# A change to a kernel

A Trainium2 kernel in Tile. Each change is traced through the code before it is run; then its result is given, and at the end why.

## The inputs

From the reference program:

~~~python
D_MODEL = 1024
BATCH = 1
SEQ = 2048
DEPTH = 1
DEC_BATCH = 8
DEC_SEQ = 16
PAST_LEN = 1024
CHUNK = 64
MIX_WIDTH = D_MODEL
RET_WIDTH = MIX_WIDTH // 2
RET_HEADS = 4
RET_HEAD_DIM = RET_WIDTH // RET_HEADS
SSM_WIDTH = MIX_WIDTH - RET_WIDTH
SSM_GROUP = 16
SSM_GROUPS = SSM_WIDTH // SSM_GROUP
SSM_STATE = 64
IN_WIDTH = 4 * RET_WIDTH + 2 * SSM_WIDTH
ROPE_BASE = 10000.0
EPS = 1e-6
DT_MIN = 1e-3
DT_MAX = 1e-1
LAMBDA_RE_MAX = -1e-4
kernel_name = "retnet_s5_parallel_heads_stream_step"
_first_inputs = setup_inputs
_narrow_inputs = setup_inputs
~~~

The reference program's inputs, by name, type and shape:

~~~text
x_prompt: float32 [1, 2048, 1024]
x_sample: float32 [8, 16, 1024]
state_ret: float32 [1, 8, 4, 128, 128]
state_ssm_re: float32 [1, 8, 32, 64]
state_ssm_im: float32 [1, 8, 32, 64]
norm_g: float32 [1, 1024]
w_in: float32 [1, 1024, 3072]
ret_norm_g: float32 [1, 4, 128]
ssm_lambda_re: float32 [1, 32, 64]
ssm_lambda_im: float32 [1, 32, 64]
ssm_log_step: float32 [1, 32]
ssm_b_re: float32 [1, 32, 64, 16]
ssm_b_im: float32 [1, 32, 64, 16]
ssm_c_re: float32 [1, 32, 16, 64]
ssm_c_im: float32 [1, 32, 16, 64]
ssm_d: float32 [1, 512]
w_glu: float32 [1, 512, 512]
b_glu: float32 [1, 512]
w_out: float32 [1, 1024, 1024]
final_norm_g: float32 [1024]
~~~

## The kernel

This version passes the check below. Parts that the changes do not touch are left out, as marked.

~~~python
import math
from contextlib import ExitStack
import numpy as np
import concourse.bass as bass
import concourse.tile as tile
from concourse import mybir
from concourse._compat import with_exitstack
F32 = mybir.dt.float32
F32R = mybir.dt.float32r
BF16 = mybir.dt.bfloat16
F16 = mybir.dt.float16
I32 = mybir.dt.int32
AF = mybir.ActivationFunctionType
OP = mybir.AluOpType
PSUM = bass.MemoryType.PSUM
DRAM = bass.MemoryType.DRAM
D = 1024
NK = 8
NH = 4
EPS = 1e-6
NCOL = 281
CW = 128 * 2 + 24 + NCOL + 16
HS = 1024.0
GAM = [1.0 - 2.0 ** (-5.0 - h) for h in range(NH)]
def host_constants():
# ... lines 26 to 33 left out
        sc = 128.0 ** -0.5
# ... lines 35 to 47 left out
    pos = np.concatenate([np.arange(2048), np.tile(1024 + np.arange(16), 8)]).astype(np.float32)
# ... lines 49 to 52 left out
def kernel_body(ctx: ExitStack, tc: tile.TileContext, eye, cst, rot, x_prompt, x_sample, state_ret,
# ... lines 54 to 59 left out
    V = nc.vector
    G = nc.gpsimd
    mm = nc.tensor.matmul
    tr = nc.tensor.transpose
    def dap(t, off, ap):
        return bass.AP(tensor=t.tensor, offset=t.offset + off, ap=ap)
    def pool(name, bufs=1, st=ctx, **kw):
        return st.enter_context(tc.tile_pool(name=name, bufs=bufs, **kw))
    def right(name, st):
        return pool(name, st=st, side="right", reuse_waits="tile")
    dr = pool("dr", space=DRAM)
    ps = pool("ps", space=PSUM)
    per = pool("per")
    ctx.enter_context(tc.manual_schedule())
    def pbank(tag, name):
        return ps.tile([128, 512], F32, tag=tag, name=name, bufs=2 if tag in ("pj", "aux") else 1)
    ud = dr.tile([512, 8, NCOL], F32, name="ud")
    gd = dr.tile([512, 8, NCOL], F32, name="gd")
    yd = dr.tile([512, 8, 280], F32, name="yd")
    od = dr.tile([17, 128, NH, 2, 128], F16, name="od")
    td = dr.tile([32, 128, 128], F32, name="td")
    wd = dr.tile([16, 128, 4, 128], F32, name="wd")
    C = per.tile([128, CW], F32, name="C")
    ident = per.tile([128, 128], F32, name="ident")
# ... lines 84 to 87 left out
    half_ = per.tile([128, 3], F32, name="half_")
# ... lines 89 to 94 left out
    gcol = per.tile([128, 20], F32, name="gcol")
    ones = per.tile([128, 128], F32, name="ones")
    V.memset(ones, 1.0)
    ngT, rgT, bgT = gcol[:, 0:8], gcol[:, 8:12], gcol[:, 12:16]
    ng2 = per.tile([128, 8], F32, name="ng2")
    ex = per.tile([128, 64], F32, name="ex")
    EX, egc, hwg = ex[:, 0:8].bitcast(I32), ex[:, 8:9].bitcast(I32), ex[:, 9:10].bitcast(I32)
    alc, alz, syc, tsc, icc = ex[:, 16:20], ex[:, 20:21], ex[:, 21:22], ex[:, 22:23], ex[:, 23:24]
    YS = per.tile([128, 16], F32, name="YS")
    def xrow(t):
        src = x_prompt if t < 16 else x_sample
        return dap(src, (t * 128 * D) if t < 16 else 0, [[D, 128], [1, D]])
    def orow(t):
        src = y_prompt if t < 16 else y_sample
        return dap(src, (t * 128 * D) if t < 16 else 0, [[D, 128], [1, D]])
    def rsqrt_col(out, ss, eb, tmp):
        G.tensor_tensor(tmp, ss, eb, OP.add)
        G.tensor_tensor(out, tmp, nhalf, OP.pow)
    class Hn:
        def __init__(self, t):
            self.t = t
        def load(self):
            self.x = R(self.t).rearrange("p k l n -> p (k l n)").bitcast(F32)
            dma(self.x, xrow(self.t))
        def stat(self):
            s = xp.tile([128, 4], F32, tag="xs", name="xs", bufs=3)
            self.s = s
            j = Sst.rearrange("p h a e -> p (h a e)").bitcast(BF16)
            act(j, self.x, AF.Square, scale=1.0 / (32.0 * HS), accum_out=s[:, 0:1])
            rsqrt_col(s[:, 2:3], s[:, 0:1], epsh, s[:, 1:2])
        def norm(self):
            V.tensor_scalar(self.x, self.x, self.s[:, 2:3], None, OP.mult)
        def half(self, q, bank="aux"):
            p = pbank(bank, "hnps")
            for j in range(4):
                k = 4 * q + j
                tr(p[:, j * 128:(j + 1) * 128], self.x[:, k * 128:(k + 1) * 128], ident)
            rt = R(self.t)
            hh = rt[:, 4 * q:4 * q + 4, 0, :]
            pv = p.rearrange("p (k n) -> p k n", k=4)
            act(hh, pv, AF.Copy)
            V.tensor_tensor(rt[:, 4 * q:4 * q + 4, 1, :], pv, hh, OP.subtract)
    wr = pool("wr", bufs=3)
    nraw = [0]
    def rawtile():
        nraw[0] += 1
        i = (nraw[0] - 1) % 8
        pl = wr if i < 3 else wr2
        return pl.tile([128, 512], F32, tag="raw", name="raw")
    class Ws:
        def __init__(self, src, dst, scale, group):
            self.src, self.dst, self.scale, self.group = src, dst, scale, group
        def load(self):
            self.raw = rawtile()
            o = self.raw
            if len(self.src.ap) == 3:
                o = o.rearrange("p (a b) -> p a b", b=128)
            dma(o, self.src)
        def split(self):
            d = self.t = self.dst()
            sc = self.group.gs[:, self.scale:self.scale + 1]
            act(d[:, 0, :], self.raw, AF.Copy, scale=sc)
            V.scalar_tensor_tensor(d[:, 1, :], self.raw, sc, d[:, 0, :], op0=OP.mult, op1=OP.subtract)
    def square(raw, a, vec):
        j = wr.tile([128, 512], BF16, tag="wv" if vec else "wj", name="wj", bufs=1)
        if vec:
            V.scalar_tensor_tensor(j, raw, 1.0, raw, op0=OP.mult, op1=OP.mult, accum_out=a)
        else:
            act(j, raw, AF.Square, accum_out=a)
    class Group:
        def __init__(self, srcs, h_=None, dst=None, norm=True):
            self.n, self.norm = len(srcs), norm
            self.ws = [Ws(src, dst(k) if dst else wtile, k if norm else 0, self) for k, src in enumerate(srcs)]
            self.h = h_
            self.gs = None
        def square(self, k, vec=False):
            if self.gs is None:
                self.c = per.tile([128, 32], F32, tag="gc", name="gc", bufs=2)
                self.gs, self.ss = self.c[:, 0:8], self.c[:, 8:16]
            square(self.ws[k].raw, self.ss[:, k:k + 1], vec)
        def pre(self):
            if self.norm:
                V.tensor_tensor(self.ss, self.ss, ng2, OP.mult)
        def mat(self, bank="sc"):
            self.p = pbank(bank, "nps")
            mm(self.p[:, 0:self.n], ones, self.ss[:, 0:self.n], start=True, stop=True)
        def fin(self):
# ... lines 182 to 199 left out
            self.vs = per.tile([128, 4], F32, tag="hv", name="hv", bufs=2)
            V.tensor_scalar(self.vs, C[:, 256 + h_:272 + h_:4], self.inv, None, OP.mult)
            V.tensor_scalar(EX[:, h_:h_ + 1], eb[:, 0:1], -8.0, None, OP.add)
            V.tensor_scalar(alc[:, h_:h_ + 1].bitcast(I32), EX[:, h_:h_ + 1], 23, None, OP.logical_shift_left)
        def scale(self, bank="sc"):
            self.pre()
            self.mat(bank)
            self.fin()
    def pump(gen, n=1):
        for _ in range(n):
            if next(gen, None) is None:
                return
# ... lines 212 to 216 left out
    EB = pt_.tile([128, 16, 2, 32], F32, name="EB")
    EA = pt_.tile([128, 16, 2, 9], F32, name="EA")
    h0 = pt_.tile([128, 2, 128], F32, name="h0")
    R8 = pt_.tile([128, 16], F32, name="R8")
    finp = pt_.tile([128, 2, 16], F32, name="finp")
    fins = pt_.tile([128, 2, 8, 16], F32, name="fins")
    R1a = right("hna", ctx).tile([128, 9, NK, 2, 128], F16, name="R1a")
    ring = pool("ring", bufs=16, side="right")
    rots = right("rots", ctx).tile([128, 17, 128], F32, name="rots")
    tp = right("tp", ctx)
    wr2 = pool("wr2", bufs=5, side="right")
    R1b = right("hnb", stR).tile([128, 8, NK, 2, 128], F16, name="R1b")
    def R(t):
        return R1a[:, t] if t < 9 else R1b[:, t - 9]
    stP = ctx.enter_context(ExitStack())
    zf = pool("setup", st=stP).tile([128, 8112], F32, name="zf")
    class Carve:
        def __init__(self):
            self.off, self.named = 0, {}
# ... lines 236 to 256 left out
    wtile = lambda: ring.tile([128, 2, 512], F16, tag="w", name="w")
    chunks = [((0, 1), 0), ((2, 3), 33), ((4, 5), 65), ((6, 7, 8), 97), ((9, 10, 11, 12), 145), ((13, 14, 15, 16), 209)]
    hns = {t: Hn(t) for t in range(17)}
    def ug_group(gate):
        return Group([dap(w_in, k * 128 * 3072 + (2560 if gate else 2048), [[3072, 128], [1, 512]]) for k in range(NK)])
    def head_group(h_):
        return Group([dap(w_in, k * 128 * 3072 + h_ * 128, [[3072, 128], [512, 4], [1, 128]]) for k in range(NK)], h_)
# ... lines 264 to 266 left out
    Sst = tp.tile([128, 2, 2, 128], F32, name="Sst", bufs=1)
# ... lines 268 to 283 left out
    def warm_up(n, w):
        for _ in range(n):
            mm(pw[:, 0:128], w, w, start=True, stop=True)
    warm_up(13, warm)
    def idle(n):
        for _ in range(n):
            yield 1
# ... lines 291 to 295 left out
    def s5_loads():
        dma(L3[:, 0, :], dap(lam_re, 0, [[128, 16], [1, 128]]))
        dma(L3[:, 1, :], dap(lam_im, 0, [[128, 16], [1, 128]]))
        dma(ls, dap(log_step, 0, [[2, 16], [1, 2]]))
        dma(hst[:, 0, :], dap(state_ssm_re, 0, [[128, 128], [1, 128]]))
        dma(hst[:, 1, :], dap(state_ssm_im, 0, [[128, 128], [1, 128]]))
        for r, src in ((0, b_re), (1, b_im)):
            dma(Bm[:, r], dap(src, 0, [[16, 128], [2048, 16], [1, 16]]))
        for r, src in ((0, c_re), (1, c_im)):
            for blk in range(2):
                for e in range(2):
                    dma(cn[:, r, blk, e * 64:(e + 1) * 64],
                        dap(src, blk * 8 * 2048 + e * 1024, [[2048, 8], [64, 16], [1, 64]]))
    def s5_setup():
# ... lines 310 to 315 left out
        Z = sa("Z", [128, 12, 16])
        nz = [0]
        def z():
            nz[0] += 1
            return Z[:, nz[0] - 1, :]
# ... lines 321 to 330 left out
        Ct = zf[:, sa.named["Bm2"][0] + 512:sa.named["Bm2"][0] + 1024].rearrange("p (a b c) -> p a b c", a=2, b=16)
        pt = pbank("sc", "cps")
        for r in range(2):
            for blk in range(2):
# ... lines 335 to 337 left out
        WS = sa("WS", [128, 6, 192], share="ws")
        def exp_(out, x, n):
            M = 12582912.0 + 127.0
            t0, t1, t2, t3 = (WS[:, i, 0:n] for i in range(4))
            V.tensor_scalar(t0, x, -87.0, 88.0, OP.max, OP.min)
            V.tensor_scalar(t1, t0, 1.4426950408889634, M, OP.mult, OP.add)
            V.tensor_scalar(t2, t1, M, None, OP.subtract)
# ... lines 345 to 353 left out
        def powers(T, k):
            n = 1
            while n < k:
                e = min(2 * n, k)
                V.tensor_scalar(T[:, n:e, :], T[:, 0:e - n, :], 2.0 ** n, None, OP.mult)
                n = e
        dt = z()
        TH = sa("TH", [128, 12, 16])
        MG = sa("MG", [128, 4, 16])
# ... lines 363 to 370 left out
        CS = sa("CS", [128, 2, 12, 16])
# ... lines 372 to 374 left out
        t0, t1, t2, t3, kf, m = (WS[:, i, :] for i in range(6))
        cq, sq = kf, m
        V.tensor_scalar(kf, th, 2.0 / math.pi, M0, OP.mult, OP.add)
        V.tensor_scalar(kf, kf, M0, None, OP.subtract)
# ... lines 379 to 394 left out
        V.tensor_scalar(t2, t2, 1.0, None, OP.add)
        V.scalar_tensor_tensor(t0, m, -1.0, m, op0=OP.mult, op1=OP.max)
        yield 1
        V.tensor_scalar(cq, t0, -1.0, 1.0, OP.mult, OP.add)
        V.tensor_scalar(t0, t0, -1.0, 2.0, OP.mult, OP.add)
        V.tensor_tensor(sq, t0, m, OP.mult)
        yield 1
        V.tensor_tensor(cs, t2, cq, OP.mult)
        V.tensor_tensor(t0, t1, sq, OP.mult)
        V.tensor_tensor(sn, t2, sq, OP.mult)
        V.tensor_tensor(t3, t1, cq, OP.mult)
        V.tensor_tensor(cs, cs, t0, OP.subtract)
# ... lines 407 to 410 left out
        def cmul(o_re, o_im, a_re, a_im, b_re_, b_im_, shape):
# ... lines 412 to 415 left out
            def s(i):
                v = w[:, i, :n]
                if len(shape) == 3:
                    v = v.rearrange("p (a b) -> p a b", a=shape[1])
                return v
# ... lines 421 to 428 left out
        PW = sa("PW", [128, 2, 9, 16])
# ... lines 430 to 463 left out
        for b4 in range(8):
# ... lines 465 to 498 left out
            for q in range(2):
                g = g0 + q
                for r in range(2):
                    mm(kp[32 * q:32 * q + 32, 0:128], Bd[:, r, g, :], ct[:, r, q, 0:8, :].rearrange("p t c -> p (t c)"),
                       start=r == 0, stop=r == 1)
            ka = sa("ka", [64, 240], 2, share="ws")
            if b4 < 2:
                G.memset(ka[:, 0:112], 0.0)
# ... lines 507 to 527 left out
                    for r in range(2):
                        V.tensor_copy(E[:, :, r, n], CS[:, r, i, :])
                if 1 < n < nmax:
                    sh = [128, 16, n - 1]
                    ub = [CS[:, r, i, :, None].to_broadcast(sh) for r in range(2)]
                    yield from cmul(E[:, :, 0, n + 1:2 * n], E[:, :, 1, n + 1:2 * n], E[:, :, 0, 1:n], E[:, :, 1, 1:n], ub[0], ub[1], sh)
                yield 1
                n, i = 2 * n, i + 1
    s5_loads()
    for t in range(9, 17):
        hns[t].load()
    dma(C, cst)
    setup = s5_setup()
    p = pbank("st", "smps")
    tr(p[:, 0:8], smalls[0:8, 0, :], ident[:8, :8])
    hns[0].stat()
    gu.square(0)
    hns[0].norm()
    gu.square(2, True)
    gu.square(1)
    V.tensor_copy(ngT, p[:, 0:8])
    V.tensor_tensor(ng2, ngT, ngT, OP.mult)
    hns[0].half(0, "aux")
    gu.square(3, True)
    hns[0].half(1, "tr")
    warm_up(20, ones)
    hns[1].stat()
    gu.square(4)
    gu.square(5, True)
    hns[1].norm()
    gu.square(6)
    gu.square(7, True)
    gu.scale()
    hns[1].half(0, "aux")
    wu[0].split()
    hns[1].half(1, "tr")
    wu[1].split()
    def rest_smalls():
        p = pbank("st", "smps")
        tr(p[:, 0:4], smalls[0:4, 1, :], ident[:4, :4])
        tr(p[:, 4:8], smalls[0:4, 2, :], ident[:4, :4])
        tr(p[:64, 8:16], smalls[0:8, 3, 0:64], ident[:8, :8])
        V.tensor_copy(rgT, p[:, 0:4])
        V.tensor_scalar(bgT, p[:, 4:8], 0.5, None, OP.mult)
        V.tensor_copy(DT, p[:64, 8:16])
    DT = sa("DT", [64, 8])
    pend_store = []
    def flush_store(keep=0):
        while len(pend_store) > keep:
            pend_store.pop(0)()
    xh = [None]
    def ubuf(ci, cb, gate):
        if gate or ci % 2:
            return ubp.tile([128, 576], F32, tag="ub", name="ub", bufs=4)
        if cb % 2 == 0:
            xh[0] = xp.tile([128, D], F32, tag="x", name="xu", bufs=2)
        return xh[0][:, 512 * (cb % 2):512 * (cb % 2) + 512]
    def evac(ci, cb, grp, gate, pj):
        ts, i0 = chunks[ci]
        nt = len(ts)
        npr, o = nt * 16, 0
        W = nt * 16 + (1 if i0 == 0 else 0)
        if 16 in ts:
            npr, W = 48, 72
        elif i0 == 0:
            o = 1
        ub = ubuf(ci, cb, gate)[:, 0:W * 8].rearrange("p (s j) -> p s j", s=8)
        dst = gd if gate else ud
        if gate:
            ev = lambda o_, i_: act(o_, i_, AF.Silu, scale=grp.inv)
        elif cb % 2:
            ev = lambda o_, i_: act(o_, i_, AF.Copy, scale=grp.inv)
        else:
            ev = lambda o_, i_: V.tensor_scalar(o_, i_, grp.inv, None, OP.mult)
        if i0 == 0:
            V.memset(ub[:, :, 0:1], 0.0)
        if 16 in ts:
            V.memset(ub[:, :, 48:72].rearrange("p s (b h) -> p s b h", h=3)[:, :, :, 0:1], 0.0)
        ev(ub[:, :, o:o + npr].rearrange("p s j -> p j s"), pj[:, :npr * 8].rearrange("p (j s) -> p j s", s=8))
        if 16 in ts:
            for hf in range(2):
                ev(ub[:, :, 49 + hf:49 + hf + 22:3].rearrange("p s b -> p b s"),
                   pj[:, 384:512].rearrange("p (b h s) -> p b h s", h=2, s=8)[:, :, hf, :])
        pend_store.append(lambda: dma(dap(dst, cb * 128 * 8 * NCOL + i0, [[8 * NCOL, 128], [NCOL, 8], [1, W]]), ub))
    def ug_mm(o, w, k, cb, t0, nt):
        rr, q = (R1a, t0) if t0 < 9 else (R1b, t0 - 9)
        hh = rr[:, q:q + nt, k, 0, :]
        hl = rr[:, q:q + nt, k, 1, :]
        c = slice(cb * 128, (cb + 1) * 128)
        ov = o[:, :nt * 128].rearrange("p (t n) -> p t n", t=nt)
        mm(ov, w[:, 0, c], hh, start=k == 0, stop=False)
        mm(ov, w[:, 0, c], hl, start=False, stop=False)
        mm(ov, w[:, 1, c], hh, start=False, stop=k == NK - 1)
    class Step:
        def __init__(self, h_, t, grp):
            self.h, self.t, self.grp, self.ws = h_, t, grp, grp.ws
        def proj(self, k):
            if k == 0:
                self.pj = pbank("pj", "pj")
            rt = R(self.t)
            hh, hl = rt[:, k, 0, :], rt[:, k, 1, :]
            w = self.ws[k].t
            mm(self.pj, hh, w[:, 0, :], start=k == 0, stop=False)
            mm(self.pj, hh, w[:, 1, :], start=False, stop=False)
            mm(self.pj, hl, w[:, 0, :], start=False, stop=k == NK - 1)
        def r0(self):
# ... lines 634 to 636 left out
            st_ = rots[:, t, 64:128]
            inv, vs = self.grp.inv, self.grp.vs
            A = tp.tile([128, 2, 2, 64], F32, tag="A", name="A", bufs=1)
            Pm = tp.tile([128, 2, 2, 64], F32, tag="Pm", name="Pm", bufs=1)
# ... lines 641 to 643 left out
            self.rot = tp.tile([128, 2, 2, 64], F32, name="rot", bufs=3)
            for a in range(2):
                G.tensor_tensor(self.rot[:, :, a, :], A[:, :, a, :], Pm[:, :, 1 - a, :], OP.add if a else OP.subtract)
            self.vt = tp.tile([128, 128], F32, name="vt", bufs=2)
            i = 0 if t < 16 else 1
            act(self.vt, pj[:, 256:384], AF.Copy, scale=vs[:, i:i + 1])
            if t == 16:
                self.v2 = tp.tile([128, 2, 128], F32, name="v2", bufs=1)
                act(self.v2[:, 0, :], pj[:, 256:384], AF.Copy, scale=vs[:, 2:3])
                act(self.v2[:, 1, :], pj[:, 256:384], AF.Copy, scale=vs[:, 3:4])
            self.gg = tp.tile([128, 128], F32, name="gg", bufs=3)
            act(self.gg, pj[:, 384:512], AF.Silu, scale=inv)
        def r1(self):
            p = pbank("tr", "qkps")
            for q in range(2):
                tr(p[:, q * 128:(q + 1) * 128], self.rot[:, q].rearrange("p a d -> p (a d)"), ident)
            self.qkT = tp.tile([128, 2, 128], F32, name="qkT", bufs=2)
            act(self.qkT, p[:, 0:256].rearrange("p (q n) -> p q n", q=2), AF.Copy)
        def r1s(self):
            self.qm = tp.tile([128, 2, 128], F32, tag="Pm", name="qm", bufs=1)
            G.memset(self.qm, 0.0)
            for a in range(2):
                o, i = (z.rearrange("p (g b j) -> p g b j", g=4, b=2)[:, :, a, :] for z in (self.qm[:, a, :], self.qkT[:, 0, :]))
                act(o, i, AF.Copy)
        def r2(self):
            p = pbank("sc", "scps")
            mm(p[:, 0:128], self.qkT[:, 1, :], self.qkT[:, 0, :], start=True, stop=True)
            self.sm = tp.tile([128, 128], F32, tag="sm", name="sm", bufs=1)
            L = 128 if self.t < 16 else 16
            V.scalar_tensor_tensor(self.sm, p[:, 0:128], float(GAM[self.h] ** -L), cmask if self.t < 16 else smask,
                                   op0=OP.mult, op1=OP.mult)
        def stats(self, o):
            h_ = self.h
            s = tp.tile([128, 4], F32, name="ss", bufs=2)
            j = tp.tile([128, 128], BF16, name="sj", bufs=1)
            act(j, o, AF.Square, scale=128.0 ** -0.5, accum_out=s[:, 0:1])
            rsqrt_col(s[:, 2:3], s[:, 0:1], (ebp if self.t < 16 else ebs)[:, h_:h_ + 1], s[:, 1:2])
            self.on = tp.tile([128, 128], F32, name="on", bufs=1)
            V.scalar_tensor_tensor(self.on, o, s[:, 2:3], self.gg, op0=OP.mult, op1=OP.mult)
        def r3(self):
            h_, t = self.h, self.t
            po = pbank("o", "ops")[:, 0:128]
            pst = pbank("st", "stps")[:, 0:128]
            S0, S1 = Sst[:, h_ % 2, t % 2, :], Sst[:, h_ % 2, (t + 1) % 2, :]
            kr = self.rot[:, 1].rearrange("p a d -> p (a d)")
# ... lines 689 to 699 left out
        def r3s_load(self):
            self.Sb = tp.tile([128, 8, 128], F32, tag="Sb", name="Sb", bufs=1)
            dma(self.Sb, dap(state_ret, self.h * 16384, [[128, 128], [65536, 8], [1, 128]]))
        def r3s(self):
            h_ = self.h
            Sb = self.Sb
            po = pbank("o", "ops")
            mm(po[:, 0:128], self.sm, self.vt, start=True, stop=False)
            for b in range(2):
                for g in range(4):
                    r = slice(32 * g, 32 * g + 32)
                    mm(po[r, 0:128], self.qm[:, b, r], Sb[:, 2 * g + b, :], start=False, stop=b == 1)
            self.stats(po[:, 0:128])
        def states(self):
            Sb = self.Sb
            kr = self.rot[:, 1].rearrange("p a d -> p (a d)")
            pq = [pbank(b, "sst")[:, 0:256] for b in ("o", "st", "sc", "tr")]
            for q in range(4):
                r = slice(32 * q, 32 * q + 32)
                mm(pq[q], kr[r, :], self.v2[r].rearrange("p a e -> p (a e)"), start=True, stop=True)
            for q in range(4):
                sv = Sb[:, 2 * q:2 * q + 2, :]
                V.scalar_tensor_tensor(sv, sv, float(GAM[self.h] ** 16), pq[q].rearrange("p (b e) -> p b e", b=2),
                                       op0=OP.mult, op1=OP.add)
            dma(dap(rs_sample, self.h * 16384, [[128, 128], [65536, 8], [1, 128]]), Sb)
        def r4(self):
            a = alc[:, self.h:self.h + 1]
            oh = self.oh = tp.tile([128, 2, 128], F16, name="oh", bufs=2)
            act(oh[:, 0, :], self.on, AF.Copy, scale=a)
            V.scalar_tensor_tensor(oh[:, 1, :], self.on, a, oh[:, 0, :], op0=OP.mult, op1=OP.subtract)
        def st(self):
            dma(dap(od, self.t * 131072 + self.h * 256, [[1024, 128], [1, 256]]), self.oh.rearrange("p l n -> p (l n)"))
    stream, hooks = [], {}
    def hook(i, f):
        hooks.setdefault(max(int(i), 0), []).append(f)
    groups = []
    def add_group(grp, first, last):
        groups.append((grp, first, last))
    def add_ug(gate, grp):
        ws = grp.ws
        first = len(stream)
        for ci, (ts, _) in enumerate(chunks):
            t0, nt = ts[0], len(ts)
            if ci == 0 and not gate:
                banks = {}
                def slot(k, t0=t0, nt=nt, banks=banks):
                    if k == 0:
                        for cb, q in enumerate(("pj", "pj", "sc", "o")):
                            banks[cb] = pbank(q, "ups")
                    for cb in range(4):
                        ug_mm(banks[cb], ws[k].t, k, cb, t0, nt)
                for k in range(NK):
                    stream.append(lambda k=k, slot=slot: slot(k))
                for cb in range(4):
                    hook(len(stream) - 1, lambda cb=cb, ci=ci, banks=banks: evac(ci, cb, grp, gate, banks[cb]))
                hook(len(stream) + 3, flush_store)
                continue
            for cb in range(4):
                cur = {}
                def slot(k, cb=cb, t0=t0, nt=nt, cur=cur):
                    if k == 0:
                        cur[0] = pbank("pj", "ups")
                    ug_mm(cur[0], ws[k].t, k, cb, t0, nt)
                for k in range(NK):
                    stream.append(lambda k=k, slot=slot: slot(k))
                hook(len(stream) - 1, lambda cb=cb, ci=ci, cur=cur: evac(ci, cb, grp, gate, cur[0]))
                hook(len(stream) + 4, flush_store)
        add_group(grp, first, len(stream) - NK)
    seq = []
    def add_head(h_, tiles):
        grp = head_group(h_)
        first = len(stream)
        for t in tiles:
            st_ = Step(h_, t, grp)
            st_.at = len(stream)
            seq.append(st_)
            for k in range(NK):
                stream.append(lambda k=k, st_=st_: st_.proj(k))
        add_group(grp, first, len(stream) - NK)
    add_ug(False, gu)
    order = list(range(9)) + [16] + list(range(9, 16))
    add_head(0, order)
    add_ug(True, ug_group(True))
    for h_ in range(1, NH):
        add_head(h_, order)
    G0 = len(stream)
    SP0 = 290
    C1 = SP0 + 14
    PER = 34
    for s in seq:
        n = s.at
        hook(n + 7, s.r0)
        hook(n + 15, s.r1)
        hook(n + 18, s.r2)
        if s.t < 16:
            hook(n + 23, s.r3)
            hook(n + 28, s.r4)
            hook(n + 32, s.st)
        else:
            hook(n, s.r3s_load)
            hook(n + 16, s.r1s)
            hook(n + 22, s.r3s)
            hook(n + 28, s.states)
            hook(n + 30, s.r4)
            hook(n + 33, s.st)
    def prep(t, i, lat, gap=2):
        hn = hns[t]
        hook(i, hn.stat)
        hook(i + 4, hn.norm)
        hook(i + lat, lambda: hn.half(0))
        hook(i + lat + gap, lambda: hn.half(1))
    for k in range(2, NK):
        hook((0, 0, 1, 2, 3, 4)[k - 2], wu[k].split)
    for t, i, j in ((2, 0, 4), (3, 2, 6)):
        hook(i, hns[t].stat)
        hook(i + 1, hns[t].norm)
        hook(j, lambda t=t: hns[t].half(0))
        hook(j, lambda t=t: hns[t].half(1))
    hook(9, rest_smalls)
    for t, i, lat in ((4, 7, 10), (5, 12, 14), (6, 24, 22), (7, 32, 20), (8, 40, 20),
                      (9, 50, 18), (10, 58, 18), (11, 66, 18), (12, 76, 16), (13, 86, 20), (14, 96, 18), (15, 104, 18), (16, 112, 16)):
        prep(t, i, lat)
    for i in range(5):
        t, n = 4 * i, 1 if i == 4 else 4
        hook(64 + 14 * i, lambda t=t, n=n: dma(rots[:, t:t + n, :], dap(rot, t * 16384, [[128, 128], [16384, n], [1, 128]])))
    sp = [None]
    def s5(name, shape, dt=F32, bufs=1):
        return sp[0].tile(shape, dt, tag=name, name=name, bufs=bufs)
    class S5:
        def __init__(self, g):
            self.g = g
        def load_v(self):
            g = self.g
            x = xp.tile([128, D], F32, tag="x", name="uraw", bufs=2)
            self.ur = x[:, 0:2 * NCOL].rearrange("p (e n) -> p e n", e=2)
            self.vr = x[:, 2 * NCOL:2 * NCOL + 256].rearrange("p (e n) -> p e n", e=2)
            dma(self.vr, dap(wd, g * 65536, [[512, 128], [128, 2], [1, 128]]))
            for e in range(2):
                dma(self.ur[:, e, :], dap(ud, (2 * g + e) * 16 * 8 * NCOL, [[NCOL, 8], [8 * NCOL, 16], [1, NCOL]]))
        def load_y(self):
            g = self.g
            x = xp.tile([128, D], F32, tag="x", name="craw", bufs=2)
            self.cr = x[:, 0:512].rearrange("p (k n) -> p k n", k=4)
            dma(self.cr[:, 2:4, :], dap(wd, g * 65536 + 256, [[512, 128], [128, 2], [1, 128]]))
            for e in range(2):
                dma(self.cr[:, e, :], dap(td, (2 * g + e) * 2048, [[65536, 8], [128, 16], [1, 128]]))
        def split_u(self, l):
            if l == 0:
                self.U = s5("U5", [128, 2, 2, NCOL], F32R, 2)
                act(self.U[:, 0], self.ur, AF.Copy)
            else:
                V.tensor_tensor(self.U[:, 1], self.ur, self.U[:, 0].bitcast(F32), OP.subtract)
        def split_v(self, l):
            if l == 0:
                self.wv = s5("wv", [128, 2, 2, 128], F32R)
                act(self.wv[:, 0], self.vr, AF.Copy)
            else:
                V.tensor_tensor(self.wv[:, 1], self.vr, self.wv[:, 0].bitcast(F32), OP.subtract)
        def split_c(self, l):
            if l == 0:
                self.wc = s5("wc", [128, 2, 4, 128], F32R)
                act(self.wc[:, 0], self.cr, AF.Copy)
            else:
                V.tensor_tensor(self.wc[:, 1], self.cr, self.wc[:, 0].bitcast(F32), OP.subtract)
        def split_h(self, l):
            H, g = self.H, self.g
            if l == 0:
                self.hl = s5("hl", [128, 2, 2, NCOL], F32R)
                act(self.hl[:, 0], H, AF.Copy)
                G.tensor_copy(finp[:, :, g:g + 1], H[:, :, 256:257])
                for e in range(2):
                    G.tensor_copy(fins[:, e, :, g:g + 1], H[:, e, 259:281:3, None])
            else:
                V.tensor_tensor(self.hl[:, 1], H, self.hl[:, 0].bitcast(F32), OP.subtract)
        def tables(self, i):
# ... lines 875 to 878 left out
            E = self.E
# ... lines 880 to 901 left out
        def v(self):
            self.pv = [pbank("aux", "vps") for e in range(2)]
            for e in range(2):
                for i, (a, b) in enumerate(((0, 0), (0, 1), (1, 0))):
                    mm(self.pv[e][:, 0:280], self.wv[:, a, e, :], self.U[:, b, e, 1:NCOL], start=i == 0, stop=i == 2)
            self.Vs = s5("Vs", [128, 2, NCOL])[:, :, 0:280]
            for e in range(2):
                for r in range(2):
                    act(self.Vs[e * 64:(e + 1) * 64, r, :], self.pv[e][r * 64:(r + 1) * 64, 0:280], AF.Copy)
        def rot1(self, i):
            E = self.E
            if i == 0:
                self.t4 = [s5(f"q{j}", [128, NCOL]) for j in range(4)]
            v, e = ((0, 0), (1, 1), (1, 0), (0, 1))[i]
            V.tensor_tensor(self.t4[i][:, 1:], self.Vs[:, v, :], E[:, e, 1:], OP.mult)
        def rot2(self, i):
            t4 = self.t4
            if i == 0:
                self.Dv = s5("dh", [128, 2, NCOL])
                V.memset(self.Dv[:, :, 0:1], 0.0)
            Dv = self.Dv
            G.tensor_tensor(Dv[:, i, 1:], t4[2 * i][:, 1:], t4[2 * i + 1][:, 1:], OP.subtract if i else OP.add)
            G.tensor_copy(Dv[:, i, 257:280:3], h0[:, i, self.g::16])
        def scan(self, i):
            if i == 0:
                self.Gs = s5("Vs", [128, 2, NCOL])
            V.tensor_tensor_scan(self.Gs[:, i, :], self.Rm, self.Dv[:, i, :], 0.0, OP.mult, OP.add)
        def unrot(self, i):
            E, Gs = self.E, self.Gs
            if i == 0:
                self.t4 = [s5(f"q{j}", [128, NCOL]) for j in range(4)]
            t4 = self.t4
            V.tensor_tensor(t4[2 * i], Gs[:, 0, :], E[:, i, :], OP.mult)
            G.tensor_tensor(t4[2 * i + 1], Gs[:, 1, :], E[:, 1 - i, :], OP.mult)
        def states(self, i):
            t4 = self.t4
            if i == 0:
                self.H = s5("dh", [128, 2, NCOL])
            e, r = i // 2, i % 2
            q = slice(e * 64, (e + 1) * 64)
            V.tensor_tensor(self.H[r * 64:r * 64 + 64, e, :], t4[2 * r][q], t4[2 * r + 1][q], OP.add if r else OP.subtract)
        def y(self):
            self.py = [pbank("aux", "yps") for e in range(2)]
            for e in range(2):
                o = self.py[e][:, 0:280]
                for i, (a, b) in enumerate(((0, 0), (0, 1), (1, 0))):
                    mm(o, self.wc[:, a, e, :], self.U[:, b, e, 1:NCOL], start=i == 0, stop=False)
                for i, (a, b) in enumerate(((0, 0), (0, 1), (1, 0))):
                    mm(o, self.wc[:, a, 2 + e, :], self.hl[:, b, e, 0:280], start=False, stop=i == 2)
        def out(self):
            self.ys = ubp.tile([128, 576], F32, tag="ub", name="ysb", bufs=4)[:, 0:560].rearrange("p (e n) -> p e n", e=2)
            for e in range(2):
                act(self.ys[:, e, :], self.py[e][:, 0:280], AF.Copy)
        def gelu1(self):
            self.gw = s5("gw", [128, 2, 280])
            act(self.gw, self.ys, AF.Square, scale=0.044715 ** 0.5, accum_out=YS[:, self.g:self.g + 1])
        def gelu2(self):
            V.scalar_tensor_tensor(self.gw, self.gw, 1.0, self.ys, op0=OP.add, op1=OP.mult)
        def gelu3(self):
            act(self.gw, self.gw, AF.Tanh, scale=0.7978845608028654)
        def gelu4(self):
            V.scalar_tensor_tensor(self.ys, self.gw, 1.0, self.ys, op0=OP.add, op1=OP.mult)
        def store(self):
            for e in range(2):
                dma(dap(yd, (2 * self.g + e) * 16 * 8 * 280, [[280, 8], [8 * 280, 16], [1, 280]]), self.ys[:, e, :])
    gps = [S5(g) for g in range(16)]
    for g, q in enumerate(gps):
        n = C1 + PER * g
        hook(n - 18, q.load_v)
        hook(n + 3, q.load_y)
        for f, at in ((q.split_v, (-7, -5)), (q.split_u, (-6, -4)), (q.tables, (-2, 0, 2, 4, 6)), (q.rot1, (7, 8, 10, 12)),
                      (q.rot2, (14, 17)), (q.scan, (18, 20)), (q.unrot, (21, 23)), (q.states, (26, 27, 29, 31)),
                      (q.split_c, (28, 32)), (q.split_h, (33, 36))):
            for i, j in enumerate(at):
                hook(n + j, lambda f=f, i=i: f(i))
        hook(n + 5, q.v)
        hook(n + 45, q.y)
        hook(n + 45, q.out)
        hook(n + 47, q.gelu1)
        hook(n + 49, q.gelu2)
        hook(n + 52, q.gelu3)
        hook(n + 55, q.gelu4)
        hook(n + 58, q.store)
    S5END = C1 + PER * 15 + 60
    def ssm_states():
        pt = pbank("aux", "fps")
        for r in range(2):
            tr(pt[:16, r * 128:(r + 1) * 128], finp[:, r, :], ident)
        for r in range(2):
            tr(pt[:, 256 + r * 128:384 + r * 128], fins[:, r].rearrange("p b g -> p (b g)"), ident)
        so = s5("E5", [128, 2, NCOL]).rearrange("p r n -> p (r n)")[:, 0:512].rearrange("p (a b) -> p a b", a=4)
        act(so[:16, 0:2, :], pt[:16, 0:256].rearrange("p (r n) -> p r n", r=2), AF.Copy)
        act(so[:, 2:4, :], pt[:, 256:512].rearrange("p (r n) -> p r n", r=2), AF.Copy)
        for r, (dp, ds) in enumerate(((hre_prompt, hre_sample), (him_prompt, him_sample))):
            for e in range(2):
                dma(dap(dp, e * 64, [[128, 16], [1, 64]]), so[:16, e, r * 64:(r + 1) * 64])
                dma(dap(ds, e * 64, [[128, 128], [1, 64]]), so[:, 2 + e, r * 64:(r + 1) * 64])
    hook(S5END - 12, ssm_states)
    wgh = {}
    def wgdst(k):
        def f():
            tg = ("wc", "hl")[k // 2]
            if k % 2 == 0:
                wgh[tg] = s5(tg, [128, 2, 2, 512], F16)
            return wgh[tg][:, k % 2]
        return f
    gg_ = Group([dap(w_glu, k * 128 * 512, [[512, 128], [1, 512]]) for k in range(4)], dst=wgdst, norm=False)
    wgl = gg_.ws
    class Wo:
        def __init__(self):
            srcs = [[dap(w_out, k * 128 * D + hf * 512, [[D, 128], [1, 512]]) for k in range(NK)] for hf in range(2)]
            self.sq = [[Ws(srcs[hf][k], None, k, self) for k in range(NK)] for hf in range(2)]
            self.ws = [[Ws(srcs[hf][k], wtile, k, self) for k in range(NK)] for hf in range(2)]
            self.c = None
        def square(self, hf, k):
            if self.c is None:
                self.c = per.tile([128, 64], F32, name="woc")
                self.gs = self.c[:, 0:8]
            square(self.sq[hf][k].raw, self.c[:, 16 + 8 * hf + k:17 + 8 * hf + k], hf)
        def pre(self):
            c = self.c
            V.tensor_tensor(c[:, 16:24], c[:, 16:24], c[:, 24:32], OP.add)
            for _ in range(2):
                V.tensor_tensor(c[:, 16:20], c[:, 16:20], rgT, OP.mult)
        def mat(self):
            self.p = pbank("sc", "nps")
            mm(self.p[:, 0:8], ones, self.c[:, 16:24], start=True, stop=True)
        def norms(self):
            self.hk = self.c[:, 8:16].bitcast(I32)
            V.tensor_scalar(self.hk, self.p[:, 0:8].bitcast(I32), 24, None, OP.logical_shift_right)
        def fin(self):
# ... lines 1033 to 1036 left out
            V.tensor_scalar(cm, cm, 77.0, 250.0, OP.add, OP.min)
            V.tensor_scalar(cm, cm, 4.0, None, OP.max)
            V.tensor_scalar(b, EX, -1.0, cm, OP.mult, OP.add)
            V.tensor_scalar(b, b, 127.0, 1.0, OP.add, OP.max)
            V.tensor_scalar(self.gs.bitcast(I32), b, 23, None, OP.logical_shift_left)
            V.tensor_tensor(self.gs[:, 0:4], self.gs[:, 0:4], rgT, OP.mult)
# ... lines 1043 to 1046 left out
    def ymax1():
        p = pbank("sc", "nps")
        tr(p[:16, 0:128], YS, ident)
        V.tensor_reduce(yc[:16, 0:1], p[:16, 0:128], mybir.AxisListType.X, OP.max)
        V.tensor_scalar(yc[:16, 4:20], ident[:16, :16], yc[:16, 0:1], None, OP.mult)
    def ymax2():
        p = pbank("sc", "nps")
        mm(p[:, 0:16], ones[:16, :], yc[:16, 4:20], start=True, stop=True)
        V.tensor_reduce(yc[:, 0:1], p[:, 0:16], mybir.AxisListType.X, OP.max)
        hy, e = yc[:, 1:2].bitcast(I32), yc[:, 2:4].bitcast(I32)
        V.tensor_scalar(hy, yc[:, 0:1].bitcast(I32), 24, None, OP.logical_shift_right)
        V.tensor_scalar(e[:, 0:1], hy, -1.0, 201.0, OP.mult, OP.add)
        V.tensor_scalar(syc.bitcast(I32), e[:, 0:1], 23, None, OP.logical_shift_left)
        V.tensor_tensor(e[:, 1:2], hy, hwg, OP.add)
        V.tensor_scalar(e[:, 1:2], e[:, 1:2], -26.0, 1.0, OP.add, OP.max)
        V.tensor_scalar(tsc.bitcast(I32), e[:, 1:2], 23, None, OP.logical_shift_left)
        V.tensor_tensor(e[:, 0:1], egc, hy, OP.subtract)
        V.tensor_scalar(e[:, 0:1], e[:, 0:1], 55.0, 250.0, OP.add, OP.min)
        V.tensor_scalar(e[:, 0:1], e[:, 0:1], 4.0, None, OP.max)
        V.tensor_copy(EX[:, 4:8], e[:, 0:1].to_broadcast([128, 4]))
        V.tensor_scalar(e[:, 0:1], e[:, 0:1], -2.0, None, OP.add)
        V.tensor_scalar(alz.bitcast(I32), e[:, 0:1], 23, None, OP.logical_shift_left)
    for i in range(1, len(groups)):
        grp = groups[i][0]
        _, f0, l0 = groups[i - 1]
        if i == 1:
            ld, sq, sc, sp_ = 9, 46, 88, [98 + 8 * k for k in range(8)]
        else:
            ld, sq, sc, sp_ = f0 + 8, f0 + 20, f0 + 64, [f0 + 78 + 7 * k for k in range(8)]
        for k in range(8):
            hook(ld + (4 if i == 1 else 5) * k, grp.ws[k].load)
            hook(sq + 5 * k, lambda grp=grp, k=k: grp.square(k))
            hook(sp_[k], grp.ws[k].split)
        hook(sc - 6, grp.pre)
        hook(sc + 4, grp.mat)
        hook(sc + 6, grp.fin)
    H3 = groups[-1][1]
    pieces = [(hf, k) for k in range(NK) for hf in range(2)]
    for j, (hf, k) in enumerate(pieces):
        hook(H3 + 4 + 3 * j, wog.sq[hf][k].load)
        hook(H3 + 14 + 3 * j, lambda hf=hf, k=k: wog.square(hf, k))
    hook(H3 + 60, wog.pre)
    hook(H3 + 68, wog.mat)
    hook(H3 + 70, wog.norms)
    for k in range(4):
        hook(H3 + 64 + 3 * k, wgl[k].load)
        hook(H3 + 76 + 3 * k, lambda k=k: gg_.square(k, k % 2))
    hook(H3 + 86, gg_.pre)
    hook(H3 + 92, gg_.mat)
    hook(H3 + 94, gg_.fin)
    YM = C1 + PER * 15 + 51
    YM += (4 - YM) % 8
    hook(YM, ymax1)
    hook(YM + 3, ymax2)
    hook(YM + 6, wog.fin)
    for k in range(4):
        hook(S5END - 12 + 3 * k, wgl[k].split)
    W0 = YM + 12
    for j, (hf, k) in enumerate(pieces):
        hook(H3 + 90 + 4 * j if j < 4 else max(W0 + 5 * j - 36, H3 + 106), wog.ws[hf][k].load)
        hook(W0 + 5 * j, wog.ws[hf][k].split)
    class Glu:
        def __init__(self, t):
            self.t, self.th = t, {}
        def loadg(self):
            t = self.t
            if t < 2:
                self.g = [s5(tg, [128, 2, 280]) for tg in (("E5", "gw"), ("Vs", "dh"))[t]]
            else:
                g = zp.tile([128, 1120], F32, tag="i1", name="gt", bufs=2).rearrange("p (c n) -> p c n", c=4)
                self.g = [g[:, 0:2, :], g[:, 2:4, :]]
            for h, g in enumerate(self.g):
                dma(g, dap(gd, t * NCOL + 1 + h * 256 * 8 * NCOL, [[8 * NCOL, 128], [128 * 8 * NCOL, 2], [1, 280]]))
        def zg(self, h):
            g = self.g[h]
            G.tensor_tensor(g, g, zb[:, 2 * h:2 * h + 2, self.t, :], OP.mult)
        def split(self):
            z = zb[:, :, self.t, :]
            self.hl = s5("U5", [128, 4, 2, 280], F16, 2)
            act(self.hl[:, :, 0, :], z, AF.Copy, scale=syc)
            for c in (slice(0, 2), slice(2, 4)):
                V.scalar_tensor_tensor(self.hl[:, c, 1, :], z[:, c], syc, self.hl[:, c, 0, :], op0=OP.mult, op1=OP.subtract)
        def mmul(self, k2):
            cb, k0 = k2 // 2, 2 * (k2 % 2)
            if k0 == 0:
                self.p = pbank("aux" if cb % 2 else "pj", "glps")[:, 0:280]
            p = self.p
            c = slice(cb * 128, (cb + 1) * 128)
            for k in (k0, k0 + 1):
                wt, hl = wgl[k].t, self.hl[:, k]
                mm(p, wt[:, 0, c], hl[:, 0, :], start=k == 0, stop=False)
                mm(p, wt[:, 0, c], hl[:, 1, :], start=False, stop=False)
                mm(p, wt[:, 1, c], hl[:, 0, :], start=False, stop=k == 3)
        def tanh(self, cb):
            pl, tg, bufs = ([(sp[0], q, 1) for q in ("q0", "q1", "q2", "q3", "Rm", "wv")] + [(ubp, "ub", 4)] * 2)[(4 * self.t + cb) % 8]
            th = self.th[cb] = pl.tile([128, 280], F32, tag=tg, name="th", bufs=bufs)
            act(th, self.p, AF.Tanh, scale=tsc, bias=bgT[:, cb:cb + 1])
        def gate(self, cb):
            th = self.th[cb]
            V.scalar_tensor_tensor(zb[:, cb, self.t, :], th, 1.0, self.g[cb // 2][:, cb % 2, :], op0=OP.add, op1=OP.mult)
    zb = R1a.rearrange("p t k l n -> p (t k l n)").bitcast(F32)[:, 0:8960].rearrange("p (c t n) -> p c t n", c=4, t=8)
    def loadz(cb):
        dma(zb[:, cb].rearrange("p t n -> p (t n)"), dap(yd, cb * 128 * 2240, [[2240, 128], [1, 2240]]))
    for cb, n in enumerate((H3 + 30, H3 + 46, H3 + 62, S5END + 2)):
        hook(n, lambda cb=cb: loadz(cb))
    glus = [Glu(t) for t in range(8)]
    hook(S5END + 12, glus[0].split)
    hook(G0 - 10, glus[1].split)
    for t in range(8):
        if t < 6:
            hook(G0 + 8 * t + 7, glus[t + 2].split)
        n = (S5END + 3, S5END + 4, G0 + 2, G0 + 4, G0 + 22, G0 + 30, G0 + 38, G0 + 46)[t]
        hook(n, glus[t].loadg)
        for h in range(2):
# ... lines 1161 to 1166 left out
    class Out:
        def __init__(self, t):
            self.t, self.p = t, {}
        def load(self):
            m = self.m = zp.tile([128, 8, 2, 128], F16, tag="mh", name="mh", bufs=3)
            nc.sync.dma_start_transpose(m[:, 0:4].rearrange("p k l n -> p (k l) n"), dap(od, self.t * 131072, [[1024, 128], [1, 1024]]))
            self.x = xp.tile([128, D], F32, tag="x", name="xo", bufs=2)
            dma(self.x, xrow(self.t))
        def split(self):
            t = self.t
            m = self.m
# ... lines 1178 to 1190 left out
        def part(self, i, lo, hi, ks):
            m = self.m
            hf = lo // 512
            cw = slice(lo - 512 * hf, hi - 512 * hf)
            if ks[0] == 0:
                self.p[i] = pbank("aux" if i % 2 else "pj", "outps")[:, 0:hi - lo]
            p = self.p[i]
            for k in ks:
                w = wog.ws[hf][k].t
                mm(p, m[:, k, 0, :], w[:, 0, cw], start=k == 0, stop=False)
                mm(p, m[:, k, 0, :], w[:, 1, cw], start=False, stop=False)
                mm(p, m[:, k, 1, :], w[:, 0, cw], start=False, stop=k == NK - 1)
        def mmul(self, i, lo, hi, first=0):
            self.part(i, lo, hi, range(first, NK))
            c, p = slice(lo, hi), self.p[i]
            if lo == 0:
                self.s = zp.tile([128, 8], F32, name="fs", bufs=2)
                self.r = zp.tile([128, D], F32, name="res", bufs=2)
            V.scalar_tensor_tensor(self.x[:, c], p, icc, self.x[:, c], op0=OP.mult, op1=OP.add)
            act(self.r[:, c], self.x[:, c], AF.Square, scale=1.0 / 32.0, accum_out=self.s[:, i:i + 1])
        def fin(self):
            s = self.s
            V.tensor_tensor(s[:, 3:4], s[:, 0:1], s[:, 1:2], OP.add)
            rsqrt_col(s[:, 5:6], s[:, 3:4], epsc, s[:, 4:5])
            for c in (slice(0, 512), slice(512, 1024)):
                V.scalar_tensor_tensor(self.r[:, c], self.x[:, c], s[:, 5:6], fg[:, c], op0=OP.mult, op1=OP.mult)
# ... lines 1217 to 1232 left out
        def store(self):
            dma(orow(self.t), self.r)
    outs = [Out(t) for t in range(17)]
    hook(G0 + 44, outs[0].load)
    hook(G0 + 46, outs[1].load)
    for t in range(8):
        for k in range(NK):
            def slot(t=t, k=k):
                glus[t].mmul(k)
            stream.append(slot)
    zp = None
    def due(i):
        return 30 * max(min(i, 104) - 20, 0) // 84 + 150 * max(i - 104, 0) // (SP0 - 104)
    for i, slot in enumerate(stream):
        if i == G0:
            stR.close()
            zp = right("zp", ctx)
        slot()
        for f in hooks.pop(i, ()):
            f()
        if i < SP0 and due(i) != due(i + 1):
            pump(setup)
        if i == SP0:
            assert next(setup, None) is None
            stP.close()
            sp[0] = pool("s5", st=stP)
    assert not hooks, hooks
    fg = zp.tile([128, D], F32, tag="i1", name="fg", bufs=2)
    dma(fg, dap(final_g, 0, [[0, 128], [1, D]]))
    outs[0].split()
    for t in range(17):
        if t + 1 < 17:
            outs[t + 1].split()
        if t == 16:
            outs[15].store()
# ... lines 1268 to 1278 left out
        if t + 2 < 17:
            outs[t + 2].load()
_CONST_NAMES = ['eye', 'cst', 'rot']
_INS = ['x_prompt', 'x_sample', 'state_ret', 'state_ssm_re', 'state_ssm_im', 'norm_g', 'w_in', 'ret_norm_g',
        'ssm_lambda_re', 'ssm_lambda_im', 'ssm_log_step', 'ssm_b_re', 'ssm_b_im', 'ssm_c_re', 'ssm_c_im',
        'ssm_d', 'w_glu', 'b_glu', 'w_out', 'final_norm_g']
_OUTS = [(1, 2048, 1024), (8, 16, 1024), (1, 1, 4, 128, 128), (1, 1, 32, 64), (1, 1, 32, 64),
         (1, 8, 4, 128, 128), (1, 8, 32, 64), (1, 8, 32, 64)]
def kernel(**inputs):
# ... lines 1288 to 1295 left out
    for name, a in [("eye", eye), ("cst", cst), ("rot", rot)] + [(n, inputs[n]) for n in _INS]:
        a = _np.ascontiguousarray(a)
        arrays[f"in_{name}_dram"] = a
        args.append(nc.dram_tensor(f"in_{name}_dram", a.shape, _mybir.dt.from_np(a.dtype), kind="ExternalInput").ap())
    for i, shape in enumerate(_OUTS):
        args.append(nc.dram_tensor(f"out_{i}_dram", shape, _mybir.dt.float32, kind="ExternalOutput").ap())
    with _tile.TileContext(nc) as tc:
        kernel_body(tc, *args)
    r = _run(nc, [arrays], core_ids=[0])
    return tuple(r.results[0][f"out_{i}_dram"] for i in range(len(_OUTS)))
~~~

## The check

Each version is built for the chip and then run in the instruction-level simulator with its race detector on. The run must end, and the outputs must be finite and agree with the reference within bounds. A version can fail by a data race, a semaphore race, a deadlock, NaN or inf, wrong values, a read of memory that it has not written, or a refusal by the build. The simulator fills memory that was never written with NaN and refuses most reads of bytes that still belong to an earlier tile. Tile gives a tile its slot at its first write; tiles of one tag take their slots in the order in which the code first writes them, while other ready work may be reordered; a deadlock over slots is found when the kernel is built. The race detector takes semaphore waits and drains, with what follows from them, as order. Queue order serves between TensorE's matmuls and transposes, except in the row-tile case below; on another engine it does not order a compute instruction's write after an earlier compute instruction's read, whatever the distance. It also counts as data races, when nothing orders them, two engines on one PSUM bank and 32-partition quadrant, reads included; two matmuls from different row tiles of one tiling mode into one bank and quadrant; and two Pool instructions in which different Q7 cores both read or both write the same 16 partitions, the cores being counted from each operand's start partition. A wait on an engine's compute instruction covers its earlier compute instructions. Most reads of SBUF or PSUM bytes last written under another tensor's name are refused, padding included.

## Change 1, to the kernel above

~~~diff
--- before.py
+++ after.py
@@ -534,8 +534,6 @@
                 yield 1
                 n, i = 2 * n, i + 1
     s5_loads()
-    for t in range(9, 17):
-        hns[t].load()
     dma(C, cst)
     setup = s5_setup()
     p = pbank("st", "smps")
@@ -763,7 +761,7 @@
                 for k in range(NK):
                     stream.append(lambda k=k, slot=slot: slot(k))
                 hook(len(stream) - 1, lambda cb=cb, ci=ci, cur=cur: evac(ci, cb, grp, gate, cur[0]))
-                hook(len(stream) + 4, flush_store)
+                hook(len(stream) + 6, flush_store)
         add_group(grp, first, len(stream) - NK)
     seq = []
     def add_head(h_, tiles):
@@ -783,9 +781,8 @@
     for h_ in range(1, NH):
         add_head(h_, order)
     G0 = len(stream)
-    SP0 = 290
-    C1 = SP0 + 14
-    PER = 34
+    SP0 = 236
+    S5AT = [252, 288, 326, 381, 436] + [490 + 32 * i for i in range(11)]
     for s in seq:
         n = s.at
         hook(n + 7, s.r0)
@@ -794,14 +791,14 @@
         if s.t < 16:
             hook(n + 23, s.r3)
             hook(n + 28, s.r4)
-            hook(n + 32, s.st)
+            hook(n + 35, s.st)
         else:
             hook(n, s.r3s_load)
             hook(n + 16, s.r1s)
             hook(n + 22, s.r3s)
             hook(n + 28, s.states)
             hook(n + 30, s.r4)
-            hook(n + 33, s.st)
+            hook(n + 36, s.st)
     def prep(t, i, lat, gap=2):
         hn = hns[t]
         hook(i, hn.stat)
@@ -819,6 +816,8 @@
     for t, i, lat in ((4, 7, 10), (5, 12, 14), (6, 24, 22), (7, 32, 20), (8, 40, 20),
                       (9, 50, 18), (10, 58, 18), (11, 66, 18), (12, 76, 16), (13, 86, 20), (14, 96, 18), (15, 104, 18), (16, 112, 16)):
         prep(t, i, lat)
+    for t, i in zip(range(9, 17), (12, 18, 25, 32, 42, 52, 62, 70)):
+        hook(i, hns[t].load)
     for i in range(5):
         t, n = 4 * i, 1 if i == 4 else 4
         hook(64 + 14 * i, lambda t=t, n=n: dma(rots[:, t:t + n, :], dap(rot, t * 16384, [[128, 128], [16384, n], [1, 128]])))
@@ -966,9 +965,9 @@
                 dma(dap(yd, (2 * self.g + e) * 16 * 8 * 280, [[280, 8], [8 * 280, 16], [1, 280]]), self.ys[:, e, :])
     gps = [S5(g) for g in range(16)]
     for g, q in enumerate(gps):
-        n = C1 + PER * g
-        hook(n - 18, q.load_v)
-        hook(n + 3, q.load_y)
+        n = S5AT[g]
+        hook(max(n - 28, SP0 + 1), q.load_v)
+        hook(n, q.load_y)
         for f, at in ((q.split_v, (-7, -5)), (q.split_u, (-6, -4)), (q.tables, (-2, 0, 2, 4, 6)), (q.rot1, (7, 8, 10, 12)),
                       (q.rot2, (14, 17)), (q.scan, (18, 20)), (q.unrot, (21, 23)), (q.states, (26, 27, 29, 31)),
                       (q.split_c, (28, 32)), (q.split_h, (33, 36))):
@@ -982,7 +981,7 @@
         hook(n + 52, q.gelu3)
         hook(n + 55, q.gelu4)
         hook(n + 58, q.store)
-    S5END = C1 + PER * 15 + 60
+    S5END = S5AT[15] + 60
     def ssm_states():
         pt = pbank("aux", "fps")
         for r in range(2):
@@ -1070,11 +1069,11 @@
         grp = groups[i][0]
         _, f0, l0 = groups[i - 1]
         if i == 1:
-            ld, sq, sc, sp_ = 9, 46, 88, [98 + 8 * k for k in range(8)]
+            ld, sq, sc, sp_ = 22, 60, 103, [112 + 6 * k for k in range(8)]
         else:
-            ld, sq, sc, sp_ = f0 + 8, f0 + 20, f0 + 64, [f0 + 78 + 7 * k for k in range(8)]
+            ld, sq, sc, sp_ = f0 - 4 if i == 3 else f0 + 8, f0 + 20, f0 + 64, [f0 + 78 + 7 * k for k in range(8)]
         for k in range(8):
-            hook(ld + (4 if i == 1 else 5) * k, grp.ws[k].load)
+            hook(ld + 5 * k, grp.ws[k].load)
             hook(sq + 5 * k, lambda grp=grp, k=k: grp.square(k))
             hook(sp_[k], grp.ws[k].split)
         hook(sc - 6, grp.pre)
@@ -1094,13 +1093,13 @@
     hook(H3 + 86, gg_.pre)
     hook(H3 + 92, gg_.mat)
     hook(H3 + 94, gg_.fin)
-    YM = C1 + PER * 15 + 51
+    YM = S5AT[15] + 51
     YM += (4 - YM) % 8
     hook(YM, ymax1)
     hook(YM + 3, ymax2)
     hook(YM + 6, wog.fin)
     for k in range(4):
-        hook(S5END - 12 + 3 * k, wgl[k].split)
+        hook(max(S5END - 12, H3 + 95) + 3 * k, wgl[k].split)
     W0 = YM + 12
     for j, (hf, k) in enumerate(pieces):
         hook(H3 + 90 + 4 * j if j < 4 else max(W0 + 5 * j - 36, H3 + 106), wog.ws[hf][k].load)
@@ -1251,7 +1250,7 @@
         for f in hooks.pop(i, ()):
             f()
         if i < SP0 and due(i) != due(i + 1):
-            pump(setup)
+            pump(setup, due(i + 1) - due(i))
         if i == SP0:
             assert next(setup, None) is None
             stP.close()
~~~

### Trace

**Step 1. Hunks in order.**
- Removed: the loop loading `hns[9..16]` into `R1b` ahead of the stream.
- `flush_store` in `add_ug` moves from `+4` to `+6` slots; it touches `ub`/`x` tiles and `ud`/`gd`.
- `SP0` 290 → 236; `C1`/`PER` give way to `S5AT`. This sets the setup end, `stP.close()` and the `s5` pool opening.
- `s.st` moves from `n+32` to `n+35` (tile 16: 33 → 36); tag `oh`, two buffers.
- The `hns[9..16]` loads return as hooks at 12, 18, 25, 32, 42, 52, 62, 70.
- `load_v` at `max(n-28, SP0+1)`, `load_y` at `n`; tag `x`, two buffers.
- `S5END` and `YM` are based on `S5AT[15]`.
- Group 1 timing becomes 22/60/103/112+6k; group 3 loads start at `f0 - 4`; tags `raw`, `gc`, `w`, bank `sc`.
- `wgl` splits at `max(S5END - 12, H3 + 95)`.
- `pump` takes a count.

**Step 2. Slot numbers.** The first `add_ug` gives 8 + 5·4·8 = 168 slots. Head 0 starts at 168, the gate group at 304, head 1 at 496, head 2 at 632, head 3 at `H3` = 768, and `G0` = 904. The stream ends at 968. `S5AT[15]` = 490 + 320 = 810, so `S5END` = 870. `YM` = 861, then (4−861)%8 = 7, giving 868. The old value was 865 + 3 = 868, so `YM` and `W0` = 880 do not move.

**Step 3. Does setup still run to its end?** `due(236)` is 30 + 150·132//132 = 180. The old `due(290)` was 30 + 150 = 180 as well. The second term now rises by up to 2 per slot, and `pump(setup, due(i + 1) - due(i))` takes both, so the pumps sum to 180. In the passing code the rise was at most 1 per slot, so 180 pumps met the same assert. The assert at 236 therefore sees the generator in the same state.

**Step 4. Is anything of S5 used before its pool or tables exist?** The earliest is `load_v` of g=0 at max(224, 237) = 237, after `sp[0] = pool("s5", st=stP)` at 236. The first `s5(...)` tile is `wv` at 252−7 = 245, and `tables` begins at 250. `wd` and `td` are written by setup, which has ended. `ud` is complete: its last evac is at slot 167 and its flush at 168+6 = 174. The removed `zf` space is taken by the same pool at the same stack level; no pool opens or closes between 236 and 290, so the space sum is unchanged.

**Step 5. The moved `hns` loads.** Tile 9 loads at 12 and has `stat` at 50; tile 12 loads at 32 against 76; tile 16 at 70 against 112. Each `stat` runs after `self.x` is set and written. Chunk `(9,10,11,12)` starts at slot 104, with `half` of tile 12 at 92 and 94. Chunk `(13..16)` starts at 136, with `half` of tile 16 at 128 and 130. No reader of `R1b` precedes its load.

**Step 6. Can the later flush block a buffer?** A non-gate `cb` starting at s evacuates at s+7, flushes at s+14, and the next evac is at s+15. So the pending list is emptied before the next evac. For `x`, cb 0 and 1 share one tile and cb 2 and 3 the other; all their stores precede the next even chunk. For the gate, `ub` has four buffers. `ysb` joins at n+45 and leaves at n+58: g=0 spans 297–310, g=1 333–346. At most two gate tiles are born inside such a span, so four later tiles never precede its store.

**Step 7. `oh` with two buffers.** `r4` writes at n+28, the store is at n+35, and the tile two steps later is first written at n+44. For tile 16 (n=240) `r4` is at 270 and `st` at 276; the tile two later comes at 284. The last `st` is 896+35 = 931, inside the stream and before `outs[0].load` at 948.

**Step 8. Tag `x` in S5, the tightest spot.** The order is uraw(g) at n−28, craw(g) at n, uraw(g+1), craw(g+1). First trips: 237, 252, 260, 288, 298, 326. Uraw1 at 260 reuses uraw0, last read at 248. Craw1 at 288 reuses craw0, last read at 284. For the gap of 32 (490 → 522), craw(g+1) falls at n+32, exactly where `split_c(1)` reads craw(g). Would the load come first and wait on a later read? Hooks of one slot run in registration order, and the loop registers `split_c` of g before `load_y` of g+1. The read is first, and uraw(g+1)'s slot, last read at n+28, is already free for the load. Uraw(g+1) at n+4 comes after the last read of uraw(g) at n−4 and that of craw(g−1), no later than n.

**Step 9. Single-buffer `s5` tags at gap 32.** `wv` is read at n+5 and rewritten at n+25. `E5` is read until n+23 and rewritten at n+30. `Vs` is read until 23, rewritten at 37; q0–q3 until 31, at 39; `dh` until 36, at 46; `wc` until 45, at 60; `hl` until 45, at 65. `U5` has two: read at n+45, its slot rewritten at n+58. All are in order. The body of `tables` is partly left out.

**Step 10. Weights and `raw`.** Group 1 loads at 22..57; `gu` raws are split by slot 5. Squares 60..95, `pre` 97, `mat` 107, `fin` 109, splits 112..154, first use 168. Group 2's loads from 176 follow 154. Group 3 loads at 300+5k; group 2 splits at 246+7k end at 295, so every raw is free. Its squares start at 324. `gc` for group 2 at 188 replaces `gu`'s, last used at 167.

**Step 11. Bank `sc`.** Group 1 holds `sc` from 107 to 109. Head steps are not running yet. Setup advances one yield at each of 107 and 108 (its 34th and 35th). If it took `sc` there, its write would wait on the later `fin`. Its printed `pbank("sc", "cps")` stands before the exponential; where it falls among the yields is left out, as is the bank of `kp`. The printed lines show no overlap. Group 2 holds 236–238; setup ends at 236 and `r2` comes at 234 and 242.

**Step 12. The tail.** `gg_.fin` is at 862 and `wgl` splits at 863, 866, 869, 872, so the scale exists. `wc` and `hl` were last read by g=15's `y` at 855. `wgl` raws are reused by the `wog` loads at 874, 874, 874 and 879, after those splits. `loadz(3)` at 872 follows g=15's store at 868, and its part of `R1a` was last read at 837. `loadg` of t=0 at 873 takes `E5` after `ssm_states` at 858; t=0's split at 882 follows `ymax2` at 871. `zg` and tanh hooks are partly left out.

**Step 13. Weighing.** No printed line gives a fault. The riskiest new access is `load_y` of g+1, a write to tag `x` that falls at n+32 with the last `split_c` read; uraw(g+1)'s slot, last read at n+28, is free for it. The remaining doubt is a deadlock from setup's unseen bank use under its new pacing. The forecast is a pass.

Verdict before the run: it passes the check (chance of passing: 82 in 100).

### Result

The version passed the check. It also gave the right result on a Trainium2 chip.

## Why change 1 passed

A near version read memory that it had not written, or went out of bounds:

~~~text
RuntimeError: Attempt to read data for sbuf tensor gc_8334 (id: 1301) accessed memory that's potentially conflicting with
  - gc_4491 (line 172, id: 528)
~~~

From that version to this one:

~~~diff
--- before.py
+++ after.py
@@ -1100,5 +1100,5 @@
     hook(YM + 6, wog.fin)
     for k in range(4):
-        hook(S5END - 12 + 3 * k, wgl[k].split)
+        hook(max(S5END - 12, H3 + 95) + 3 * k, wgl[k].split)
     W0 = YM + 12
     for j, (hf, k) in enumerate(pieces):
~~~

The deciding rule comes from the code and the message: a reader written into the stream must follow the write of its bytes, or it finds the slot's earlier tile.

The GLU weights' `split` reads `self.group.gs`, columns 0:8 of a tile of tag `gc` (`bufs=2`). Before that, `square` writes columns of `self.c[:, 8:16]`; of columns 0:8, the one that `split` reads comes from `gg_.fin` (body left out, so likely). It is hooked at `H3 + 94`: 168 + 136 + 192 + 136 + 136 = 768, so slot 862.

The passing kernel had `S5END` = 304 + 510 + 60 = 874, so its first split fell at 862 too, behind `fin` because `hook(H3 + 94, gg_.fin)` is registered earlier. `S5AT` moves `S5END` to 810 + 60 = 870. The near version's `S5END - 12 + 3 * k` gave 858, 861, 864, 867: two splits ahead of `fin`. Its run was refused on `gc_8334`, "potentially conflicting" with `gc_4491`, an older tile of that tag, likely the slot's previous holder; the message names no reading instruction.

`max(S5END - 12, H3 + 95) + 3 * k` gives 863, 866, 869, 872, all after 862. The version passed the check and was right on a chip.

The trace in hindsight. Step 12 decided it: `gg_.fin` at 862 and splits at 863 to 872, "so the scale exists". It did not note that the old 862 held by registration order. Step 13 ranked the `x` slot in `load_y` as the riskiest access, while the near run points to the `gc` scale.

Recounted: 180 pumps, 34th and 35th yield, and the `wog` loads at 874, 874, 874, 879.

Steps 9, 11 and 12 rested partly on left-out bodies (`tables`, setup's banks, `zg` hooks). The pass settles step 11's open doubt about a deadlock over `sc`.

To carry over. When a phase is moved earlier in a slot-hooked schedule, recompute every hook derived from its end against the producers anchored elsewhere, above all where the old order was a tie broken by registration.
